# A change to a kernel

A Trainium2 kernel in raw Bass. Each change is traced through the code before it is run; then its result is given, and at the end why.

## The inputs

From the reference program:

~~~python
D_MODEL = 2048
BATCH = 1
SEQ = 256
DEPTH = 1
HY_WIDTH = D_MODEL // 2
HY_ORDER = 2
FILT_EMB = 33
FILT_BANDS = (FILT_EMB - 1) // 2
FILT_HIDDEN = 64
MIN_DECAY = math.log(1e-2) / 1.5
MAX_DECAY = math.log(1e-2) / 0.3
SG_CHUNK = 128
SG_GROUPS = 8
SG_WIDTH = D_MODEL // 2
SG_HEAD_DIM = SG_WIDTH // SG_GROUPS
N_HY_COLS = 3 * HY_WIDTH
N_SG_COLS = 2 * SG_WIDTH
N_GATE_COLS = 2 * D_MODEL
N_IN = N_HY_COLS + N_SG_COLS + N_GATE_COLS
N_EXPERT_GROUPS = 4
EXPERTS_PER_GROUP = 4
N_EXPERTS = N_EXPERT_GROUPS * EXPERTS_PER_GROUP
TOP_K_INNER = 2
D_EXPERT = D_MODEL // 4
EPS = 1e-6
kernel_name = 'hybrid_hyena_sgu_hmoe_encoder'
~~~

The reference program's inputs, by name, type and shape:

~~~text
x: float32 [1, 256, 2048]
g_mix: float32 [1, 2048]
w_in: float32 [1, 2048, 9216]
b_in: float32 [1, 9216]
conv_w: float32 [1, 3, 3072]
conv_b: float32 [1, 3072]
filt_w1: float32 [1, 33, 64]
filt_b1: float32 [1, 64]
filt_w2: float32 [1, 64, 64]
filt_b2: float32 [1, 64]
filt_w3: float32 [1, 64, 4096]
filt_freq: float32 [1, 64]
hy_skip: float32 [1, 2, 1024]
sg_ln_g: float32 [1, 1024]
sg_ln_b: float32 [1, 1024]
sg_w: float32 [1, 8, 128, 128]
sg_b: float32 [1, 8, 128]
w_hy_out: float32 [1, 1024, 2048]
w_sg_out: float32 [1, 1024, 2048]
w_out: float32 [1, 2048, 2048]
g_ffn: float32 [1, 2048]
w_rg: float32 [1, 2048, 4]
b_rg: float32 [1, 4]
w_re: float32 [1, 4, 2048, 4]
b_re: float32 [1, 4, 4]
w_gate: float32 [1, 16, 2048, 512]
w_up: float32 [1, 16, 2048, 512]
w_down: float32 [1, 16, 512, 2048]
g_final: float32 [2048]
~~~

## The kernel

This version passes the check below. Parts that the changes do not touch are left out, as marked.

~~~python
import math
from contextlib import ExitStack
import concourse.bass as bass
from concourse import mybir
F32 = mybir.dt.float32
F32R = mybir.dt.float32r
I32 = mybir.dt.int32
ACT = mybir.ActivationFunctionType
ALU = mybir.AluOpType
AX = mybir.AxisListType.X
P = 128
L = 256
TB = L // P
D = 2048
KD = D // P
W = D // 2
CT = W // P
N = 512
# ... lines 19 to 23 left out
GROUPS, PER = 4, 4
FE = D // 4
CAP = 128
EPS = 1e-6
UK = 2
RAW, SPLIT = 8, 4
# ... lines 30 to 35 stand in the diff
def static_le(value, bound):
    return isinstance(value, int) and value <= bound
def build(nc, x, w_in, w_hy_out, w_sg_out, w_out, w_gate, w_up, w_down, b_in, filt_w3, hy_skip,
          ln_g, ln_b, g_ffn, g_final, b_router,
# ... lines 40 to 42 left out
    with ctx:
        def sb(name, shape, dt=F32):
            return ctx.enter_context(nc.sbuf_tensor(name, shape, dt))
        def sem(name):
            return ctx.enter_context(nc.semaphore(name))
        def region(name, words, *layouts):
            made = []
            for layout in layouts:
                with ExitStack() as sub:
                    made.append([sub.enter_context(nc.sbuf_tensor(n, s, d)) for n, s, d in layout])
# ... lines 53 to 57 left out
        feat_hi = sb("feat_hi", [P, KD * L], F32R)
        feat_lo = sb("feat_lo", [P, KD * L], F32R)
        mid_hi = sb("mid_hi", [P, CT * L], F32R)
        mid_lo = sb("mid_lo", [P, CT * L], F32R)
        wide = sb("wide", [P, TB * D])
        ident = sb("ident", [P, P])
        before = sb("before", [P, P])
        ones = sb("ones", [P, P])
        slots = sb("slots", [P, CAP])
# ... lines 67 to 74 left out
        wr = sb("wr", [P, KD, 20])
        brt = sb("brt", [P, TB, 20])
        stat = sb("stat", [P, 64])
        var = sb("var", [P, 4, TB])
        rstd = sb("rstd", [P, 4, TB])
        minus_half = sb("minus_half", [P, TB])
        (x_tok,), (prod_y, k_resp), (zt, zpad), (x2_tok,) = region(
# ... lines 82 to 84 left out
            [("zt", [P, TB, N], F32), ("zpad", [P, 4, L + 2], F32)],
            [("x2_tok", [P, TB, D], F32)])
        (z_all, v_tok), (_, yhy_hi, yhy_lo), (gf_row, h_t), moe = region(
            "region_z", 4 * CT * L,
# ... lines 89 to 99 stand in the diff
             ("hp_skip", [1, N], F32)],
            [("lng", [P, W], F32), ("lnb", [P, W], F32), ("sgw", [P, 8, P], F32)],
            [("filt_a", [P, L], F32), ("filt_b", [P, L], F32), ("filt_c", [P, L], F32), ("w1s", [EMB, HID], F32),
             ("w2s", [HID, P], F32), ("zp", [EMB, L], F32)],
            [("gl_row", [P, D], F32)])
        filt_a, filt_b, filt_c, w1s, w2s, zp = filt_mem
        vt = z_all[:, 0]
# ... lines 107 to 116 stand in the diff
        rounds = sb("rounds", [P, 1], I32)
        bank = ctx.enter_context(nc.psum_tensor("bank", [P, 8, N], F32))
        ld = [sem(f"weights_loaded_{i}") for i in range(RAW)]
        hi_done, lo_done, unit_done = sem("hi_done"), sem("lo_done"), sem("unit_done")
        bias_in = [sem("bias_in_0"), sem("bias_in_1")]
# ... lines 122 to 130 stand in the diff
            "xr_lo", "xr_t", "y_out", "y_ready", "yg_hi", "yg_lo", "yhy_hi_s", "yhy_lo_s", "ysg", "ysg_hi", "ysg_lo",
            "ysg_t", "z_t", "zpad_ready", "zt_ready")}
        class Order:
            def __init__(self, eng, s):
                self.eng, self.s, self.base, self.k = eng, s, 0, 0
            def link(self, ins):
                ins.then_inc(self.s, 1)
                self.k += 1
                self.eng.wait_ge(self.s, self.base + self.k)
            def enter(self, base):
                self.base, self.k = base, 0
        feat_hi_k = feat_hi[:].rearrange("p (k t) -> p k t", k=KD)
        feat_lo_k = feat_lo[:].rearrange("p (k t) -> p k t", k=KD)
        mid_hi_k = mid_hi[:].rearrange("p (k t) -> p k t", k=CT)
# ... lines 145 to 152 stand in the diff
        vt_c = vt.rearrange("p (c t) -> p c t", c=CT)
        z_flat = z_all[:].rearrange("p r n -> p (r n)")
        def pair(c):
# ... lines 156 to 158 left out
        def _(sp):
            def load(idx8, u, src):
                n = 8 * idx8 + u - RAW + 1
                if not static_le(n, 0):
                    sp.wait_ge(lo_done, n)
                sp.dma_start(raw[:, u % RAW], src).then_inc(ld[u % RAW], 16)
            def rows(w):
# ... lines 166 to 169 left out
            def bias_chunk(k, col):
                sp.dma_start(bias[:, k], b_in[0:1, bass.ds(col, N)].partition_broadcast(P)).then_inc(bias_in[k], 16)
# ... lines 172 to 195 left out
            sp.wait_ge(S["ot_ready"], 5)
            for b in range(TB):
                sp.dma_start(x2_tok[:, b], x[0, b * P:(b + 1) * P]).then_inc(S["x_again"], 16)
# ... lines 199 to 201 left out
            def expert(i8, pos, e, kinds):
                for kind in kinds:
                    if kind in "gu":
                        w = (w_gate if kind == "g" else w_up)[0]
                        for u in range(8):
                            src = w[bass.ds(e, 1), u * UK * P:(u + 1) * UK * P, :].rearrange(
# ... lines 208 to 218 left out
            def group(i8, g):
                pos = expert(i8, 0, g * PER, "gu")
                for e in range(1, PER):
                    pos = expert(i8, pos, g * PER + e, "gu")
                    pos = expert(i8, pos, g * PER + e - 1, "d")
                assert expert(i8, pos, g * PER + PER - 1, "d") == 96
# ... lines 225 to 241 left out
                pool.tensor_tensor(rstd[:, n], var[:, n], minus_half[:], ALU.pow).then_inc(S["rstd_ready"], 1)
        @block.scalar
        def _(act):
# ... lines 245 to 251 left out
            def splits(i8, lo_, hi_, hooks={}):
                for u in range(lo_, hi_):
                    split_hi(i8, u)
                    for f in hooks.get(u, ()):
                        f()
# ... lines 257 to 323 left out
            def h3_load(o, h):
# ... lines 325 to 330 left out
                act.dma_start(hp_skip[:], hy_skip[0, bass.ds(o, 1), h * N:(h + 1) * N]).then_inc(S[f"h3_in_{h}"], 16)
# ... lines 332 to 337 left out
            def k_evac(s):
                act.wait_ge(S["k_mm"], s + 1)
                for q in range(2):
                    ins = nc.scalar.activation(k_resp[:, 2 * q:2 * q + 2], bank[:, 4 + 2 * q:6 + 2 * q], ACT.Copy)
                ins.then_inc(S["k_ready"], 1)
            def sigmoid(n):
                act.wait_ge(S["biased"], n + 5)
                nc.scalar.activation(sig[:], sig[:], ACT.Sigmoid).then_inc(S["sig_ready"], 1)
            def next_h3(s, o, h):
                act.wait_ge(S["hsd_ready"], s + 1)
                h3_load(o, h)
            h3_load(0, 0)
            with act.Fori(0, 2) as o:
# ... lines 351 to 357 left out
                act.wait_ge(S["hsd_ready"], 2 * o + 2)
                h3_load(1, 0)
            act.wait_ge(S["ot_ready"], 5)
            nc.scalar.activation(yhy_hi[:], vt, ACT.Copy).then_inc(S["yhy_hi_s"], 1)
            with act.Fori(0, 2) as o:
                splits(D8 + 3 * o, 0, 24, {
# ... lines 364 to 366 left out
            act.dma_start(gf_row[:], g_ffn.partition_broadcast(P)).then_inc(S["gf_in"], 16)
            act.wait_ge(S["h3_in_0"], 192)
            act.dma_start(gl_row[:], g_final.partition_broadcast(P)).then_inc(S["gl_in"], 16)
# ... lines 370 to 429 stand in the diff
                                     accum_out=stat[:, 20 + b:21 + b]).then_inc(S["sumsq3"], 1)
        @block.vector
        def _(dve):
            order = Order(dve, S["dve_order"])
            link = order.link
            V = nc.vector
            def splits(i8, lo_, hi_, hooks={}):
                for u in range(lo_, hi_):
                    dve.wait_ge(hi_done, 8 * i8 + u + 1)
                    V.tensor_tensor(w_lo[:, u % SPLIT], raw[:, u % RAW], w_hi[:, u % SPLIT],
                                    ALU.subtract).then_inc(lo_done, 1)
                    for f in hooks.get(u, ()):
                        f()
            def mean_square(n, src):
                V.tensor_scalar(var[:, n], src, 1.0 / D, EPS, ALU.mult, ALU.add).then_inc(S["var_ready"], 1)
            dve.wait_ge(S["sumsq"], TB)
            mean_square(0, stat[:, 0:2])
            for q in range(KD // 2):
                for j in range(2):
                    k = 2 * q + j
                    dve.wait_ge(S["xr_hi"], 2 * q + 2)
                    V.scalar_tensor_tensor(feat_lo_k[:, k], bank[:, 4 + q % 4, j * L:(j + 1) * L], g_mix[:, k:k + 1],
                                           feat_hi_k[:, k], ALU.mult, ALU.subtract).then_inc(S["xr_lo"], 1)
# ... lines 453 to 464 left out
            V.tensor_scalar(a2[:, 1], a2[:, 0], fvec[:, 3:4], None, ALU.mult).then_inc(S["a2_ready"], 1)
            def sg_add(c, par):
                dve.wait_ge(unit_done, 8 * (A8 + c) + 8)
                dve.wait_ge(bias_in[par], 16 * (c // 2 + 1))
                for b in range(TB):
                    ins = V.tensor_tensor(wide_t[:, b, c * N:(c + 1) * N], pair(par)[:, b], bias[:, par], ALU.add)
                ins.then_inc(S["biased"], 1)
# ... lines 472 to 474 left out
            def layer_norm():
                dve.wait_ge(S["gelu_done"], 4)
# ... lines 477 to 488 left out
                    V.tensor_tensor(v, v, lnb[:], ALU.add).then_inc(S["ln_done"], 1)
# ... lines 490 to 533 left out
            dve.sem_inc(S["ot_ready"], 1)
            dve.sem_inc(S["merged_ready"], 1)
            def h_evac(s, o, h):
                dve.wait_ge(S["filt_mm"], s + 1)
                dve.wait_ge(S[f"h3_in_{h}"], 64 * o + 64)
                link(V.tensor_tensor(prod_y[:, 0:2], bank[:, 4:6], dec[:], ALU.mult))
                link(V.tensor_tensor(prod_y[0:1, 0], prod_y[0:1, 0], hp_skip[:], ALU.add))
                V.tensor_tensor(prod_y[:, 2:4], bank[:, 6:8], dec[:], ALU.mult).then_inc(S["hsd_ready"], 1)
# ... lines 542 to 559 left out
            def gate_add(n, par, turn):
                dve.wait_ge(bias_in[par], 16 * (turn + 3))
                for b in range(TB):
                    ins = V.tensor_tensor(sig[:, b], bank[:, b], bias[:, par], ALU.add)
                ins.then_inc(S["biased"], 1)
            def merge(n, chunk, add):
                dve.wait_ge(S["sig_ready"], n + 1)
                dst = wide_t[:, :, bass.ds(chunk * N, N)]
                if add:
                    link(V.tensor_tensor(sig[:], bank[:, 2:4], sig[:], ALU.mult))
                    V.tensor_tensor(dst, dst, sig[:], ALU.add).then_inc(S["merged_ready"], 1)
                else:
                    V.tensor_tensor(dst, bank[:, 2:4], sig[:], ALU.mult).then_inc(S["merged_ready"], 1)
            def gate_done(i8, u):
                dve.wait_ge(unit_done, 8 * i8 + u)
            def turn(i8, n0, t0, o, add, extra):
                hooks = {}
# ... lines 577 to 593 left out
            k0 = order.base + order.k
# ... lines 595 to 607 left out
            V.tensor_tensor(yhy_lo[:], vt, yhy_hi[:], ALU.subtract).then_inc(S["yhy_lo_s"], 1)
            k0 = order.base + order.k
            per = 2
            with dve.Fori(0, 2) as o:
                order.enter(k0 + per * o)
                turn(D8 + 3 * o, 4 + 2 * o, 2 + o, o, True, {})
                assert order.k == per, order.k
            order.enter(k0 + 2 * per)
            for q in range(KD // 2):
                dve.wait_ge(S["m_hi"], q + 1)
                V.tensor_tensor(feat_lo[:, q * N:(q + 1) * N], bank[:, 4 + q % 4], feat_hi[:, q * N:(q + 1) * N],
# ... lines 619 to 647 stand in the diff
                return v.unsqueeze(2).to_broadcast([P, TB, 4])
            mg, m1, m2 = stat[:, 24:26], stat[:, 26:28], stat[:, 28:30]
            tie = stat[:, 30:32]
            def first_max(dst, vals, m):
                link(V.tensor_reduce(m, vals, AX, ALU.max))
                link(V.tensor_tensor(dst, vals, bc4(m), ALU.is_equal))
# ... lines 654 to 659 stand in the diff
            link(V.tensor_tensor(oh[:, 0], lg, bc4(mg), ALU.subtract))
            dve.sem_inc(S["r_log"], 1)
            dve.sem_inc(S["oh_ready"], 1)
            sel = lesel[:].rearrange("p b (g e) -> p b g e", g=GROUPS)
            for b in range(TB):
                link(V.tensor_tensor(sel[:, b], le[:, b], G1[:, b].unsqueeze(2).to_broadcast([P, 4, 4]), ALU.mult))
            link(V.tensor_reduce(le1, sel.rearrange("p b g e -> p b e g"), AX, ALU.add))
            first_max(E1, le1, m1)
            link(V.scalar_tensor_tensor(le2, E1, -3.0e38, le1, ALU.mult, ALU.add))
# ... lines 669 to 674 stand in the diff
            dve.wait_ge(S["r_exp2"], 1)
            t2, w1_, w2_ = stat[:, 16:18], stat[:, 34:36], stat[:, 36:38]
            link(V.tensor_scalar(w1_, t2, 1.0, None, ALU.add))
            link(V.tensor_tensor(w1_, w1_, psel, ALU.mult))
            link(V.reciprocal(w1_, w1_))
            link(V.tensor_tensor(w2_, w1_, t2, ALU.mult))
# ... lines 681 to 759 stand in the diff
            mean_square(3, stat[:, 20:22])
            dve.wait_ge(S["rstd_ready"], 4)
            for b in range(TB):
                V.scalar_tensor_tensor(wide_t[:, b], x2_tok[:, b], rstd[:, 3, b:b + 1], gl_row[:],
                                       ALU.mult, ALU.mult).then_inc(S["y_out"], 1)
        @block.tensor
        def _(pe):
            mm = nc.tensor.matmul
            def gemm(i8, u0, n, lhs, acc, hooks={}, rows=TB, start=True, stop=True, k0=0, kend=None):
                hi, lo = lhs
                for u in range(n):
                    pe.wait_ge(lo_done, 8 * i8 + u0 + u + 1)
                    s = (u0 + u) % SPLIT
                    for j in range(UK):
                        k = k0 + UK * u + j
                        first, last_k = start and u == 0 and j == 0, stop and u == n - 1 and j == UK - 1
                        for b in range(rows):
                            cols = slice(b * P, (b + 1) * P)
                            mm(acc[b], hi[:, k, cols], w_hi[:, s, j], start=first, stop=False)
                            mm(acc[b], hi[:, k, cols], w_lo[:, s, j], start=False, stop=False)
                            last = mm(acc[b], lo[:, k, cols], w_hi[:, s, j], start=False, stop=last_k)
                    last.then_inc(unit_done, 1)
                    for f in hooks.get(u0 + u, ()):
                        f()
                return last
            def acc(p):
                return [bank[:, 2 * p], bank[:, 2 * p + 1]]
            feat = (feat_hi_k, feat_lo_k)
# ... lines 788 to 792 left out
            for q in range(KD // 2):
                if q >= 4:
                    pe.wait_ge(S["xr_lo"], 2 * (q - 4) + 2)
                for j in range(2):
                    for b in range(TB):
                        k = 2 * q + j
                        last = nc.tensor.transpose(bank[:, 4 + q % 4, j * L + b * P:j * L + (b + 1) * P],
                                                   wide_t[:, b, k * P:(k + 1) * P], ident[:])
                last.then_inc(S["xr_t"], 1)
            pe.wait_ge(S["xr_lo"], KD)
            pe.wait_ge(S["filt_in"], 48)
            mm(bank[0:HID, 4, 0:L], w1s[:], zp[:], start=True, stop=True).then_inc(S["f_mm"], 1)
# ... lines 805 to 862 left out
            def transform(rhs_c, rhs_s):
                for f in range(4):
                    rhs = rhs_c if f < 2 else rhs_s
                    for b in range(TB):
                        last = mm(bank[:, 4 + f], dft_f[:, b, f * P:(f + 1) * P], rhs[b], start=b == 0, stop=b == TB - 1)
                return last
            def response(s):
                pe.wait_ge(S["hsd_ready"], s + 1)
                pe.wait_ge(S["tables_in"], 32)
                transform([prod_y[:, 0], prod_y[:, 1]], [prod_y[:, 2], prod_y[:, 3]]).then_inc(S["k_mm"], 1)
            def spectrum(s, h):
                pe.wait_ge(S["k_ready"], s + 1)
                v = [v_tok[:, b, h * N:(h + 1) * N] for b in range(TB)]
                transform(v, v).then_inc(S["u_mm"], 1)
            def inverse(s):
                pe.wait_ge(S["y_ready"], s + 1)
                for j in range(4):
                    for f in range(4):
                        last = mm(bank[:, 4 + j // 2, (j % 2) * L:(j % 2 + 1) * L], prod_y[:, f, j * P:(j + 1) * P],
                                  dft_i[:, f], start=f == 0, stop=f == 3)
                last.then_inc(S["inv_mm"], 1)
            def turn(i8, n0, o, proj, hooks):
                pe.wait_ge(S["biased"], n0 + 4)
                gemm(i8, 0, 8, feat, acc(0), hooks)
                pe.wait_ge(S["merged_ready"], n0 + 1)
# ... lines 888 to 890 left out
                pe.wait_ge(S["merged_ready"], n0 + 2)
# ... lines 892 to 906 left out
            with pe.Fori(0, 2) as o:
                turn(D8 + 3 * o, 4 + 2 * o, o, yhy, {})
            pe.wait_ge(S["merged_ready"], 9)
            for q in range(KD // 2):
                if q >= 4:
                    pe.wait_ge(S["m_lo"], q - 3)
                for j in range(2):
                    for b in range(TB):
                        k = 2 * q + j
                        last = nc.tensor.transpose(bank[:, 4 + q % 4, j * L + b * P:j * L + (b + 1) * P],
# ... lines 917 to 1016 stand in the diff
    t = np.linspace(0.0, 1.0, L, dtype=f32)[:, None]
    bands = np.linspace(1e-4, (EMB - 1) // 2 - 1, (EMB - 1) // 2, dtype=f32)
    w = (f32(2.0 * math.pi / L) * np.arange(L, dtype=f32))[:, None]
# ... lines 1020 to 1036 left out
def kernel(**inputs):
# ... lines 1038 to 1041 left out
    def cols(v, order=None):
# ... lines 1043 to 1073 left out
~~~

## The check

Each version is built for the chip and then run in the instruction-level simulator with its race detector on. The run must end, and the outputs must be finite and agree with the reference within bounds. A version can fail by a data race, a semaphore race, a deadlock, NaN or inf, wrong values, a read of memory that it has not written, or a refusal by the build. The simulator fills memory that was never written with NaN and refuses most reads of bytes that still belong to an earlier tile.

## Change 1, to the kernel above

~~~diff
--- before.py
+++ after.py
@@ -30,6 +30,7 @@
 MAGIC = 1.5 * 2.0 ** 23
 PI_HI = 6.28125
 PI_LO = 2.0 * math.pi - PI_HI
+GATHER_AT, GATHER_BANK = [81, 84, 87, 90], [3, 0, 1, 3]
 GATE_AT = [0] + [16 + 24 * e for e in range(PER - 1)]
 DOWN_AT = [32 + 24 * e for e in range(PER - 1)] + [88]
 A8, B8, C8, D8, E8, M8 = 0, 4, 10, 16, 22, 26
@@ -89,11 +90,11 @@
             [("z_all", [P, 3, CT * L], F32), ("v_tok", [P, TB, W], F32)],
             [("skip_v", [P, CT * L], F32), ("yhy_hi", [P, CT * L], F32R), ("yhy_lo", [P, CT * L], F32R)],
             [("gf_row", [P, D], F32), ("h_t", [P, KD, L], F32)],
-            [("sil", [P, N], F32), ("prod", [P, N], F32), ("perm", [P, TB, CAP], F32R),
-             ("perm_f", [P, TB, CAP], F32), ("perm_t", [P, TB * CAP], F32R), ("skip_m", [P, L], F32),
+            [("sil", [P, N], F32), ("prod", [P, N], F32), ("perm", [P, TB, CAP], F32),
+             ("perm_t", [P, TB * CAP], F32R), ("skip_m", [P, 2 * L], F32),
              ("y_hi", [P, D], F32R), ("y_lo", [P, D], F32R),
              ("act_hi", [P, 2, N], F32R), ("act_lo", [P, 2, N], F32R)])
-        sil, prod, perm, perm_f, perm_t, _, y_hi, y_lo, act_hi, act_lo = moe
+        sil, prod, perm, perm_t, _, y_hi, y_lo, act_hi, act_lo = moe
         (dft_f, dft_i, dec, w3s, hp_skip), (lng, lnb, sgw), filt_mem, (gl_row,) = region(
             "region_t", 8 * N,
             [("dft_f", [P, TB, N], F32), ("dft_i", [P, 4, L], F32), ("dec", [P, TB, N], F32), ("w3s", [P, N], F32),
@@ -107,10 +108,8 @@
         a2 = sb("a2", [P, 2, L])
         sig = sb("sig", [P, TB, N])
         oh = sb("oh", [P, 12, TB, 4])
-        posi = sb("posi", [P, 8, TB])
+        posi = sb("posi", [P, 9, TB])
         comb = sb("comb", [P, TB, 4])
-        comb_hi = sb("comb_hi", [P, TB, 4], F32R)
-        comb_lo = sb("comb_lo", [P, TB, 4], F32R)
         combg = sb("combg", [P, 4])
         lesel = sb("lesel", [P, TB, 16])
         logits = sb("logits", [P, TB, 20])
@@ -122,9 +121,9 @@
         S = {n: sem(n) for n in (
             "a2_ready", "act_hi_s", "act_lo_s", "act_order", "act_t", "biased", "comb_mm", "combg_s", "consts_in",
             "conv_done", "dve_order", "f_arg", "f_mm", "f_sin", "filt_in", "filt_mm", "ga_hi", "ga_lo", "ga_mm",
-            "gelu_done", "gf_in", "gl_in", "h3_in_0", "h3_in_1", "h_ev_act", "h_ev_dve", "h_hi_s", "h_lo_s", "h_ready", "h_tr",
-            "half_in", "hsd_ready", "inv_mm", "k_mm", "k_ready", "ln_done", "m_hi", "m_lo", "m_t", "merged_ready",
-            "mix_done", "moe_done", "oh_ready", "ot_ready", "out_done", "perm_r", "perm_ready", "perm_t_s",
+            "gelu_done", "gf_in", "gl_in", "h3_in_0", "h3_in_1", "h_ev_act", "h_ev_dve", "h_ready", "h_tr",
+            "h_norm", "half_in", "hsd_ready", "inv_mm", "k_mm", "k_ready", "ln_done", "m_hi", "m_lo", "m_t", "merged_ready",
+            "mix_done", "moe_done", "oh_ready", "ot_ready", "out_done", "perm_ready", "perm_t_s",
             "perm_tr", "pos_mm", "prod_done", "r_exp", "r_exp2", "r_log", "r_m12", "r_mm", "route_ready",
             "rstd_ready", "sc_add", "sc_mm", "sg_in", "sig_ready", "silu_done", "sumsq", "sumsq2", "sumsq3",
             "tables_in", "u_mm", "v_t", "var_ready", "vtok_ready", "x_again", "x_in", "x_mid", "xr", "xr_hi",
@@ -145,8 +144,6 @@
         mid_lo_k = mid_lo[:].rearrange("p (k t) -> p k t", k=CT)
         yhy_hi_k = yhy_hi[:].rearrange("p (k t) -> p k t", k=CT)
         yhy_lo_k = yhy_lo[:].rearrange("p (k t) -> p k t", k=CT)
-        h_hi = feat_hi[:].rearrange("p (b d) -> p b d", b=TB)
-        h_lo = feat_lo[:].rearrange("p (b d) -> p b d", b=TB)
         xg_hi = mid_hi[:].rearrange("p (k s) -> p k s", k=KD)
         xg_lo = mid_lo[:].rearrange("p (k s) -> p k s", k=KD)
         wide_t = wide[:].rearrange("p (b d) -> p b d", b=TB)
@@ -370,60 +367,84 @@
             for q in range(KD // 2):
                 act.wait_ge(S["m_t"], q + 1)
                 nc.scalar.activation(feat_hi[:, q * N:(q + 1) * N], bank[:, 4 + q % 4], ACT.Copy).then_inc(S["m_hi"], 1)
-            splits(E8, 0, 8)
-            with act.Fori(1, 4) as c:
-                splits(E8 + c, 0, 8)
-            act.wait_ge(S["x_mid"], 4)
+            def square(c):
+                act.wait_ge(S["x_mid"], c + 1)
+                for b in range(TB):
+                    nc.scalar.activation(sig[:, b], x2_tok[:, b, c * N:(c + 1) * N], ACT.Square,
+                                         accum_out=stat[:, 48 + 4 * b + c:49 + 4 * b + c]).then_inc(S["sumsq2"], 1)
+            def h_evac(c):
+                act.wait_ge(S["h_tr"], c + 1)
+                nc.scalar.activation(h_t[:, 4 * c:4 * c + 2].rearrange("p k t -> p (k t)"), bank[:, 4],
+                                     ACT.Copy).then_inc(S["h_ev_act"], 1)
+            hooks = {}
+            for c in range(3):
+                hooks[8 * c + 12] = [lambda c=c: square(c)]
+                hooks[8 * c + 15] = [lambda c=c: h_evac(c)]
+            splits(E8, 0, 32, hooks)
+            square(3)
+            h_evac(3)
+            act.wait_ge(S["rstd_ready"], 3)
+            act.wait_ge(S["h_tr"], 4)
             for b in range(TB):
-                nc.scalar.activation(wide_t[:, b], x2_tok[:, b], ACT.Square,
-                                     accum_out=stat[:, 4 + b:5 + b]).then_inc(S["sumsq2"], 1)
-            for b in range(TB):
-                act.wait_ge(S["h_ready"], b + 1)
-                nc.scalar.activation(h_hi[:, b], wide_t[:, b], ACT.Copy).then_inc(S["h_hi_s"], 1)
-            for q in range(0, KD // 2, 2):
-                act.wait_ge(S["h_tr"], q + 1)
-                nc.scalar.activation(h_t[:, 2 * q:2 * q + 2].rearrange("p k t -> p (k t)"), bank[:, 4 + q % 4],
-                                     ACT.Copy).then_inc(S["h_ev_act"], 1)
+                nc.scalar.activation(wide_t[:, b], wide_t[:, b], ACT.Copy,
+                                     scale=rstd[:, 2, b:b + 1]).then_inc(S["h_norm"], 1)
+            nc.scalar.activation(perm_t[:, 0:P], ident[:], ACT.Copy, scale=0.0)
+            nc.scalar.activation(perm_t[:, P:2 * P], ident[:], ACT.Copy, scale=0.0).then_inc(S["perm_t_s"], 1)
             act.wait_ge(S["r_log"], 1)
             nc.scalar.activation(oh[:, 1], oh[:, 0], ACT.Exp).then_inc(S["r_exp"], 1)
             act.wait_ge(S["r_m12"], 1)
             nc.scalar.activation(stat[:, 16:18], stat[:, 14:16], ACT.Exp).then_inc(S["r_exp2"], 1)
-            def group(i8, i, g):
-                act.wait_ge(S["perm_ready"], i + 1)
-                nc.scalar.activation(perm[:], perm_f[:], ACT.Copy).then_inc(S["perm_r"], 1)
-                act.wait_ge(S["perm_tr"], i + 1)
-                nc.scalar.activation(perm_t[:], bank[:, 3, 0:L], ACT.Copy).then_inc(S["perm_t_s"], 1)
-                for q in range(4):
-                    act.wait_ge(S["ga_mm"], 4 * i + q + 1)
-                    nc.scalar.activation(mid_hi[:, q * N:(q + 1) * N], bank[:, 4 + q], ACT.Copy).then_inc(S["ga_hi"], 1)
+            def gather_evac(n, q, src):
+                act.wait_ge(S["ga_mm"], 4 * n + q + 1)
+                nc.scalar.activation(mid_hi[:, q * N:(q + 1) * N], bank[:, src], ACT.Copy).then_inc(S["ga_hi"], 1)
+            def y_evac(q):
+                nc.scalar.activation(y_hi[:, q * N:(q + 1) * N], bank[:, 4 + q], ACT.Copy).then_inc(S["yg_hi"], 1)
+            for q in range(4):
+                gather_evac(0, q, 4 + q)
+            act.wait_ge(S["ga_lo"], 4)
+            y_evac(0)
+            y_evac(1)
+            def group(i8, i):
+                def y_evac_last(q):
+                    act.wait_ge(unit_done, 8 * i8 + (2 * q - 6))
+                    y_evac(q)
+                def y_evac_here(q):
+                    act.wait_ge(unit_done, 8 * i8 + (90 + 2 * q))
+                    y_evac(q)
+                def perm_evac():
+                    act.wait_ge(S["perm_tr"], i + 1)
+                    act.wait_ge(S["sc_mm"], 8 * i + 8)
+                    nc.scalar.activation(perm_t[:], bank[:, 3, 0:L], ACT.Copy).then_inc(S["perm_t_s"], 1)
                 def silu(e):
                     act.wait_ge(unit_done, 8 * i8 + GATE_AT[e] + 8)
                     if e:
                         act.wait_ge(S["prod_done"], PER * i + e)
+                    else:
+                        act.wait_ge(S["ga_lo"], 4 * i + 4)
                     nc.scalar.activation(sil[:], bank[:, 0], ACT.Silu).then_inc(S["silu_done"], 1)
                 def act_split_hi(e):
                     act.wait_ge(S["act_t"], PER * i + e + 1)
                     if e >= 2:
                         act.wait_ge(unit_done, 8 * i8 + DOWN_AT[e - 2] + 8)
                     nc.scalar.activation(act_hi[:, e % 2], bank[:, 2], ACT.Copy).then_inc(S["act_hi_s"], 1)
-                splits(i8, 0, 16, {11: [lambda: silu(0)]})
+                hooks = {1: [lambda: y_evac_last(2)], 3: [lambda: y_evac_last(3)], 11: [lambda: silu(0)],
+                         15: [perm_evac], 93: [lambda: y_evac_here(0)], 95: [lambda: y_evac_here(1)]}
                 for e in range(1, PER):
-                    p = 16 + 24 * (e - 1)
-                    hooks = {p + 11: [lambda e=e: act_split_hi(e - 1), lambda e=e: silu(e)]}
-                    if e == PER - 1:
-                        hooks[p + 23] = [lambda e=e: act_split_hi(e)]
-                    splits(i8, p, p + 24, hooks)
-                splits(i8, 88, 96)
+                    hooks[GATE_AT[e] + 11] = [lambda e=e: act_split_hi(e - 1), lambda e=e: silu(e)]
+                hooks[87] = [lambda: act_split_hi(PER - 1)]
                 for q in range(4):
-                    act.wait_ge(unit_done, 8 * i8 + 96)
-                    nc.scalar.activation(y_hi[:, q * N:(q + 1) * N], bank[:, 4 + q], ACT.Copy).then_inc(S["yg_hi"], 1)
+                    hooks.setdefault(GATHER_AT[q] + 4, []).append(lambda q=q: gather_evac(i + 1, q, GATHER_BANK[q]))
+                splits(i8, 0, 96, hooks)
             with act.Fori(0, GROUPS) as g:
-                group(M8 + 12 * g, g, g)
+                group(M8 + 12 * g, g)
             act.wait_ge(S["route_ready"], 1)
             more = act.value_load(rounds[0:1, 0:1], min_val=0, max_val=1)
             with act.If(more != 0):
                 with act.Fori(0, GROUPS) as g:
-                    group(M8 + 12 * GROUPS + 12 * g, GROUPS + g, g)
+                    group(M8 + 12 * GROUPS + 12 * g, GROUPS + g)
+            act.wait_ge(unit_done, more * (96 * GROUPS) + (8 * M8 + 96 * GROUPS))
+            y_evac(2)
+            y_evac(3)
             act.wait_ge(S["moe_done"], 1)
             for b in range(TB):
                 nc.scalar.activation(wide_t[:, b], x2_tok[:, b], ACT.Square,
@@ -619,29 +640,37 @@
                                 ALU.subtract).then_inc(S["m_lo"], 1)
             def residual(c):
                 dve.wait_ge(unit_done, 8 * (E8 + c) + 8)
-                if isinstance(c, int) and c == 0:
+                if c == 0:
                     dve.wait_ge(S["x_again"], 16 * TB)
-                dst = x2_tok[:, :, bass.ds(c * N, N)]
-                V.tensor_tensor(dst, bank[:, 0:2], dst, ALU.add).then_inc(S["x_mid"], 1)
-            splits(E8, 0, 8)
-            residual(0)
-            with dve.Fori(1, 4) as c:
-                splits(E8 + c, 0, 8)
-                residual(c)
-            dve.wait_ge(S["sumsq2"], TB)
+                    dve.wait_ge(S["gf_in"], 16)
+                cols = slice(c * N, (c + 1) * N)
+                dst = x2_tok[:, :, cols]
+                V.tensor_tensor(dst, bank[:, 2 * (c % 2):2 * (c % 2) + 2], dst, ALU.add).then_inc(S["x_mid"], 1)
+                dve.wait_ge(S["x_mid"], c + 1)
+                for b in range(TB):
+                    ins = V.tensor_tensor(wide_t[:, b, cols], x2_tok[:, b, cols], gf_row[:, cols], ALU.mult)
+                ins.then_inc(S["h_ready"], 1)
+            def h_evac(c):
+                dve.wait_ge(S["h_tr"], c + 1)
+                V.tensor_copy(h_t[:, 4 * c + 2:4 * c + 4].rearrange("p k t -> p (k t)"), bank[:, 5]
+                              ).then_inc(S["h_ev_dve"], 1)
+            hooks = {}
+            for c in range(3):
+                hooks[8 * c + 11] = [lambda c=c: residual(c)]
+                hooks[8 * c + 15] = [lambda c=c: h_evac(c)]
+            splits(E8, 0, 32, hooks)
+            residual(3)
+            h_evac(3)
+            dve.wait_ge(S["sumsq2"], 4 * TB)
+            link(V.tensor_reduce(stat[:, 4:6], stat[:, 48:56].rearrange("p (b c) -> p b c", b=TB), AX, ALU.add))
             mean_square(2, stat[:, 4:6])
+            link(V.memset(posi[:, 8], -1.0))
             dve.wait_ge(S["rstd_ready"], 3)
-            dve.wait_ge(S["gf_in"], 16)
+            dve.wait_ge(S["r_mm"], 1)
             for b in range(TB):
-                V.scalar_tensor_tensor(wide_t[:, b], x2_tok[:, b], rstd[:, 2, b:b + 1], gf_row[:],
-                                       ALU.mult, ALU.mult).then_inc(S["h_ready"], 1)
-            for q in range(1, KD // 2, 2):
-                dve.wait_ge(S["h_tr"], q + 1)
-                V.tensor_copy(h_t[:, 2 * q:2 * q + 2].rearrange("p k t -> p (k t)"), bank[:, 4 + q % 4]
-                              ).then_inc(S["h_ev_dve"], 1)
-            dve.wait_ge(S["r_mm"], TB)
-            for b in range(TB):
-                link(V.tensor_tensor(logits[:, b], bank[:, 2 + b, 0:20], brt[:, b], ALU.add))
+                ins = V.scalar_tensor_tensor(logits[:, b], bank[:, 6 + b, 0:20], rstd[:, 2, b:b + 1], brt[:, b],
+                                             ALU.mult, ALU.add)
+            link(ins)
             lg = logits[:, :, 0:4]
             le = logits[:, :, 4:20].rearrange("p b (g e) -> p b g e", g=GROUPS)
             def bc4(v):
@@ -654,6 +683,11 @@
                 link(V.tensor_tensor(dst, dst, rank[:], ALU.mult))
                 link(V.tensor_reduce(tie, dst, AX, ALU.max))
                 link(V.tensor_tensor(dst, dst, bc4(tie), ALU.is_equal))
+            def make_perm(i):
+                pv = posi[:, bass.ds(i, 1), :].rearrange("p i b -> p (i b)")
+                for b in range(TB):
+                    ins = V.tensor_scalar(perm[:, b], slots[:], pv[:, b:b + 1], None, ALU.is_equal)
+                ins.then_inc(S["perm_ready"], 1)
             G1 = oh[:, 2]
             E1, E2, le1, le2 = oh[:, 3], oh[:, 4], oh[:, 5], oh[:, 6]
             first_max(G1, lg, mg)
@@ -669,6 +703,18 @@
             first_max(E2, le2, m2)
             link(V.tensor_tensor(stat[:, 14:16], m2, m1, ALU.subtract))
             dve.sem_inc(S["r_m12"], 1)
+            dve.wait_ge(S["pos_mm"], 1)
+            pos = oh[:, 8]
+            for b in range(TB):
+                link(V.scalar_tensor_tensor(pos[:, b], bank[:, 2 + b, 32:36], 1.0, G1[:, b], ALU.add, ALU.mult))
+            for r in range(2):
+                for b in range(TB):
+                    link(V.tensor_scalar(posi[:, 4 * r:4 * r + 4, b], pos[:, b], 1.0 + CAP * r, None, ALU.subtract))
+            make_perm(0)
+            link(V.tensor_copy(oh[:, 9, 0], bank[:, 2, 64:68]))
+            link(V.tensor_reduce(stat[:, 40:41], oh[:, 9, 0], AX, ALU.max))
+            link(V.tensor_scalar(stat[:, 41:42], stat[:, 40:41], CAP + 0.5, None, ALU.is_gt))
+            link(V.tensor_copy(rounds[:], stat[:, 41:42]))
             dve.wait_ge(S["r_exp"], 1)
             psel = stat[:, 32:34]
             link(V.tensor_reduce(psel, oh[:, 1], AX, ALU.add))
@@ -681,79 +727,70 @@
             link(V.tensor_tensor(comb[:], E1, bc4(w1_), ALU.mult))
             link(V.tensor_tensor(oh[:, 7], E2, bc4(w2_), ALU.mult))
             link(V.tensor_tensor(comb[:], comb[:], oh[:, 7], ALU.add))
-            link(V.tensor_copy(comb_hi[:], comb[:]))
-            link(V.tensor_tensor(comb_lo[:], comb[:], comb_hi[:], ALU.subtract))
-            dve.wait_ge(S["pos_mm"], 1)
-            pos = oh[:, 8]
-            for b in range(TB):
-                link(V.scalar_tensor_tensor(pos[:, b], bank[:, 2 + b, 32:36], 1.0, G1[:, b], ALU.add, ALU.mult))
-            for r in range(2):
-                for b in range(TB):
-                    link(V.tensor_scalar(posi[:, 4 * r:4 * r + 4, b], pos[:, b], 1.0 + CAP * r, None, ALU.subtract))
-            link(V.tensor_copy(oh[:, 9, 0], bank[:, 2, 64:68]))
-            link(V.tensor_reduce(stat[:, 40:41], oh[:, 9, 0], AX, ALU.max))
-            link(V.tensor_scalar(stat[:, 41:42], stat[:, 40:41], CAP + 0.5, None, ALU.is_gt))
-            link(V.tensor_copy(rounds[:], stat[:, 41:42]))
             dve.sem_inc(S["route_ready"], 1)
-            for b in range(TB):
-                dve.wait_ge(S["h_hi_s"], b + 1)
-                V.tensor_tensor(h_lo[:, b], wide_t[:, b], h_hi[:, b], ALU.subtract).then_inc(S["h_lo_s"], 1)
-            def make_perm(i):
-                pv = posi[:, bass.ds(i, 1), :].rearrange("p i b -> p (i b)")
-                for b in range(TB):
-                    ins = V.tensor_scalar(perm_f[:, b], slots[:], pv[:, b:b + 1], None, ALU.is_equal)
-                    if b == 0:
-                        link(ins)
-                ins.then_inc(S["perm_ready"], 1)
-            def group(i8, i, g):
-                make_perm(i)
-                dve.wait_ge(S["comb_mm"], i + 1)
+            def gather_evac(n, q, src):
+                dve.wait_ge(S["ga_hi"], 4 * n + q + 1)
+                V.tensor_tensor(mid_lo[:, q * N:(q + 1) * N], bank[:, src], mid_hi[:, q * N:(q + 1) * N],
+                                ALU.subtract).then_inc(S["ga_lo"], 1)
+            def y_evac(n, q):
+                dve.wait_ge(S["yg_hi"], 4 * n + q + 1)
+                V.tensor_tensor(y_lo[:, q * N:(q + 1) * N], bank[:, 4 + q], y_hi[:, q * N:(q + 1) * N],
+                                ALU.subtract).then_inc(S["yg_lo"], 1)
+            def scatter_add(n, s, src):
+                dve.wait_ge(S["sc_mm"], 8 * n + s + 1)
+                dst = x2_tok[:, s % 2, (s // 2) * N:(s // 2 + 1) * N]
+                V.tensor_tensor(dst, bank[:, src], dst, ALU.add).then_inc(S["sc_add"], 1)
+            def combg_copy(n):
+                dve.wait_ge(S["comb_mm"], n + 1)
+                if not static_le(n, 0):
+                    dve.wait_ge(S["prod_done"], PER * n)
                 V.tensor_copy(combg[:], bank[:, 2, 0:4]).then_inc(S["combg_s"], 1)
-                for q in range(4):
-                    dve.wait_ge(S["ga_hi"], 4 * i + q + 1)
-                    V.tensor_tensor(mid_lo[:, q * N:(q + 1) * N], bank[:, 4 + q], mid_hi[:, q * N:(q + 1) * N],
-                                    ALU.subtract).then_inc(S["ga_lo"], 1)
-                dve.wait_ge(S["combg_s"], i + 1)
+            for q in range(4):
+                gather_evac(0, q, 4 + q)
+            combg_copy(0)
+            y_evac(0, 0)
+            y_evac(0, 1)
+            def group(i8, i):
                 def product(e):
                     dve.wait_ge(S["silu_done"], PER * i + e + 1)
                     dve.wait_ge(unit_done, 8 * i8 + GATE_AT[e] + 16)
                     if e:
                         dve.wait_ge(S["act_t"], PER * i + e)
+                    else:
+                        dve.wait_ge(S["combg_s"], i + 1)
                     V.scalar_tensor_tensor(prod[:], bank[:, 1], combg[:, e:e + 1], sil[:],
                                            ALU.mult, ALU.mult).then_inc(S["prod_done"], 1)
                 def act_split_lo(e):
                     dve.wait_ge(S["act_hi_s"], PER * i + e + 1)
                     V.tensor_tensor(act_lo[:, e % 2], bank[:, 2], act_hi[:, e % 2],
                                     ALU.subtract).then_inc(S["act_lo_s"], 1)
-                splits(i8, 0, 16)
+                def next_perm():
+                    dve.wait_ge(S["perm_tr"], i + 1)
+                    make_perm(i + 1)
+                hooks = {1: [lambda: y_evac(i, 2)], 3: [lambda: y_evac(i, 3)], 60: [next_perm],
+                         84: [lambda: combg_copy(i + 1)], 93: [lambda: y_evac(i + 1, 0)], 95: [lambda: y_evac(i + 1, 1)]}
+                for e in range(PER):
+                    hooks.setdefault(GATE_AT[e] + 19, []).append(lambda e=e: product(e))
                 for e in range(1, PER):
-                    p = 16 + 24 * (e - 1)
-                    hooks = {p + 3: [lambda e=e: product(e - 1)], p + 11: [lambda e=e: act_split_lo(e - 1)]}
-                    if e == PER - 1:
-                        hooks[p + 19] = [lambda e=e: product(e)]
-                        hooks[p + 23] = [lambda e=e: act_split_lo(e)]
-                    splits(i8, p, p + 24, hooks)
-                splits(i8, 88, 96)
+                    hooks.setdefault(GATE_AT[e] + 11, []).append(lambda e=e: act_split_lo(e - 1))
+                hooks[87] = [lambda: act_split_lo(PER - 1)]
                 for q in range(4):
-                    dve.wait_ge(S["yg_hi"], 4 * i + q + 1)
-                    V.tensor_tensor(y_lo[:, q * N:(q + 1) * N], bank[:, 4 + q], y_hi[:, q * N:(q + 1) * N],
-                                    ALU.subtract).then_inc(S["yg_lo"], 1)
+                    hooks.setdefault(GATHER_AT[q] + 4, []).append(lambda q=q: gather_evac(i + 1, q, GATHER_BANK[q]))
                 for s in range(8):
-                    b, q = s // 4, s % 4
-                    dve.wait_ge(S["sc_mm"], 8 * i + s + 1)
-                    dst = x2_tok[:, b, q * N:(q + 1) * N]
-                    V.tensor_tensor(dst, bank[:, s % 4], dst, ALU.add).then_inc(S["sc_add"], 1)
-                dve.wait_ge(S["sc_add"], 8 * i + 8)
-            k0 = order.base + order.k
+                    hooks.setdefault(s + 5, []).append(lambda s=s: scatter_add(i, s, 2 + s % 2))
+                splits(i8, 0, 96, hooks)
             with dve.Fori(0, GROUPS) as g:
-                order.enter(k0 + g)
-                group(M8 + 12 * g, g, g)
-                assert order.k == 1
+                group(M8 + 12 * g, g)
             more = dve.value_load(rounds[0:1, 0:1], min_val=0, max_val=1)
             with dve.If(more != 0):
                 with dve.Fori(0, GROUPS) as g:
-                    order.enter(k0 + GROUPS + g)
-                    group(M8 + 12 * GROUPS + 12 * g, GROUPS + g, g)
+                    group(M8 + 12 * GROUPS + 12 * g, GROUPS + g)
+            n = more * GROUPS + GROUPS
+            y_evac(n, 2)
+            y_evac(n, 3)
+            for s in range(8):
+                scatter_add(n, s, s % 4)
+            dve.wait_ge(S["sc_add"], 8 * n + 8)
             dve.wait_ge(S["gl_in"], 16)
             dve.sem_inc(S["moe_done"], 1)
             dve.wait_ge(S["sumsq3"], TB)
@@ -917,100 +954,141 @@
                                                    wide_t[:, b, k * P:(k + 1) * P], ident[:])
                 last.then_inc(S["m_t"], 1)
             pe.wait_ge(S["m_lo"], KD // 2)
-            gemm(E8, 0, 8, feat, acc(0))
-            with pe.Fori(1, 4) as c:
-                pe.wait_ge(S["x_mid"], c)
-                gemm(E8 + c, 0, 8, feat, acc(0))
-            pe.wait_ge(S["h_ready"], TB)
-            for q in range(KD // 2):
-                if q >= 4:
-                    pe.wait_ge(S["h_ev_dve" if q % 2 else "h_ev_act"], (q - 4) // 2 + 1)
-                for j in range(2):
+            def h_transpose(c):
+                pe.wait_ge(S["h_ready"], c + 1)
+                if c:
+                    pe.wait_ge(S["h_ev_act"], c)
+                    pe.wait_ge(S["h_ev_dve"], c)
+                for j in range(4):
                     for b in range(TB):
-                        k = 2 * q + j
-                        last = nc.tensor.transpose(bank[:, 4 + q % 4, j * L + b * P:j * L + (b + 1) * P],
+                        k = 4 * c + j
+                        last = nc.tensor.transpose(bank[:, 4 + j // 2, (j % 2) * L + b * P:(j % 2) * L + (b + 1) * P],
                                                    wide_t[:, b, k * P:(k + 1) * P], ident[:])
                 last.then_inc(S["h_tr"], 1)
-            pe.wait_ge(S["h_ev_act"], KD // 4)
-            pe.wait_ge(S["h_ev_dve"], KD // 4)
-            for b in range(TB):
-                for k in range(KD):
-                    last = mm(bank[:, 2 + b, 0:20], h_t[:, k, b * P:(b + 1) * P], wr[:, k], start=k == 0, stop=k == KD - 1)
-                last.then_inc(S["r_mm"], 1)
+            def router(c):
+                pe.wait_ge(S["h_ev_act"], c + 1)
+                pe.wait_ge(S["h_ev_dve"], c + 1)
+                for b in range(TB):
+                    for k in range(4 * c, 4 * c + 4):
+                        last = mm(bank[:, 6 + b, 0:20], h_t[:, k, b * P:(b + 1) * P], wr[:, k],
+                                  start=k == 0, stop=k == KD - 1)
+                return last
+            hooks = {}
+            for c in range(3):
+                hooks[8 * c + 12] = [lambda c=c: h_transpose(c)]
+                if c < 2:
+                    hooks[8 * c + 17] = [lambda c=c: router(c)]
+            for c in range(4):
+                if c >= 2:
+                    pe.wait_ge(S["x_mid"], c - 1)
+                gemm(E8, 8 * c, 8, feat, acc(c % 2), hooks)
+            router(2)
+            h_transpose(3)
+            router(3).then_inc(S["r_mm"], 1)
             pe.wait_ge(S["oh_ready"], 1)
             mm(bank[:, 2, 32:36], before[:], oh[:, 2, 0], start=True, stop=True)
             mm(bank[:, 3, 32:36], ones[:], oh[:, 2, 0], start=True, stop=False)
             mm(bank[:, 3, 32:36], before[:], oh[:, 2, 1], start=False, stop=True)
             mm(bank[:, 2, 64:68], ones[:], oh[:, 2, 0], start=True, stop=False)
             mm(bank[:, 2, 64:68], ones[:], oh[:, 2, 1], start=False, stop=True).then_inc(S["pos_mm"], 1)
+            def gather(n, q, dst):
+                for kk in range(4):
+                    k = 4 * q + kk
+                    for b in range(TB):
+                        last = mm(bank[:, dst, kk * CAP:(kk + 1) * CAP], wide_t[:, b, k * P:(k + 1) * P], perm[:, b],
+                                  start=b == 0, stop=b == TB - 1)
+                last.then_inc(S["ga_mm"], 1)
+            def comb_gather(n):
+                pe.wait_ge(S["perm_ready"], n + 1)
+                for b in range(TB):
+                    last = mm(bank[:, 2, 0:4], perm[:, b], comb[:, b], start=b == 0, stop=b == TB - 1)
+                last.then_inc(S["comb_mm"], 1)
+            def scatter(s, dst):
+                b, q = s % 2, s // 2
+                mm(bank[:, dst], perm_t[:, b * P:(b + 1) * P], y_hi[:, q * N:(q + 1) * N], start=True, stop=False)
+                mm(bank[:, dst], perm_t[:, b * P:(b + 1) * P], y_lo[:, q * N:(q + 1) * N], start=False,
+                   stop=True).then_inc(S["sc_mm"], 1)
+            pe.wait_ge(S["perm_ready"], 1)
+            pe.wait_ge(S["h_norm"], TB)
+            for q in range(4):
+                gather(0, q, 4 + q)
             pe.wait_ge(S["route_ready"], 1)
-            pe.wait_ge(S["h_lo_s"], TB)
-            def group(i8, i, g):
-                pe.wait_ge(S["perm_ready"], i + 1)
-                for b in range(TB):
-                    last = nc.tensor.transpose(bank[:, 3, b * P:(b + 1) * P], perm_f[:, b], ident[:])
-                last.then_inc(S["perm_tr"], 1)
-                pe.wait_ge(S["perm_r"], i + 1)
-                for b in range(TB):
-                    mm(bank[:, 2, 0:4], perm[:, b], comb_hi[:, b], start=b == 0, stop=False)
-                    last = mm(bank[:, 2, 0:4], perm[:, b], comb_lo[:, b], start=False, stop=b == TB - 1)
-                last.then_inc(S["comb_mm"], 1)
-                for q in range(4):
-                    for kk in range(4):
-                        k = 4 * q + kk
-                        dst = bank[:, 4 + q, kk * CAP:(kk + 1) * CAP]
-                        for b in range(TB):
-                            mm(dst, h_hi[:, b, k * P:(k + 1) * P], perm[:, b], start=b == 0, stop=False)
-                            last = mm(dst, h_lo[:, b, k * P:(k + 1) * P], perm[:, b], start=False, stop=b == TB - 1)
-                    last.then_inc(S["ga_mm"], 1)
-                pe.wait_ge(S["ga_lo"], 4 * i + 4)
-                pe.wait_ge(S["combg_s"], i + 1)
+            comb_gather(0)
+            def group(i8, i):
                 def gate(e):
                     if e:
                         pe.wait_ge(S["silu_done"], PER * i + e)
-                    gemm(i8, GATE_AT[e], 8, (xg_hi, xg_lo), [bank[:, 0]], rows=1)
+                    gemm(i8, GATE_AT[e], 8, (xg_hi, xg_lo), [bank[:, 0]], hooks, rows=1)
                 def up(e):
                     if e:
                         pe.wait_ge(S["prod_done"], PER * i + e)
-                    gemm(i8, GATE_AT[e] + 8, 8, (xg_hi, xg_lo), [bank[:, 1]], rows=1)
+                    gemm(i8, GATE_AT[e] + 8, 8, (xg_hi, xg_lo), [bank[:, 1]], hooks, rows=1)
                 def act_transpose(e):
                     pe.wait_ge(S["prod_done"], PER * i + e + 1)
                     if e:
                         pe.wait_ge(S["act_lo_s"], PER * i + e)
+                    else:
+                        pe.wait_ge(S["sc_add"], 8 * i + 8)
+                    if e == PER - 1:
+                        pe.wait_ge(S["combg_s"], i + 2)
                     for k in range(4):
                         last = nc.tensor.transpose(bank[:, 2, k * P:(k + 1) * P], prod[:, k * P:(k + 1) * P], ident[:])
                     last.then_inc(S["act_t"], 1)
-                def down(e, hooks={}):
+                def down(e):
                     pe.wait_ge(S["act_lo_s"], PER * i + e + 1)
                     for c in range(4):
                         gemm(i8, DOWN_AT[e] + 2 * c, 2,
                              (act_hi[:, e % 2].rearrange("p (k s) -> p k s", k=4),
                               act_lo[:, e % 2].rearrange("p (k s) -> p k s", k=4)),
                              [bank[:, 4 + c]], hooks, rows=1, start=e == 0, stop=e == PER - 1)
+                def scatter_last(s):
+                    if s % 2 == 0:
+                        pe.wait_ge(S["yg_lo"], 4 * i + s // 2 + 1)
+                    if s >= 2:
+                        pe.wait_ge(S["sc_add"], 8 * i + s - 1)
+                    scatter(s, 2 + s % 2)
+                def perm_transpose():
+                    pe.wait_ge(S["sc_add"], 8 * i + 8)
+                    for b in range(TB):
+                        last = nc.tensor.transpose(bank[:, 3, b * P:(b + 1) * P], perm[:, b], ident[:])
+                    last.then_inc(S["perm_tr"], 1)
+                def comb_next():
+                    pe.wait_ge(S["act_lo_s"], PER * i + PER - 1)
+                    comb_gather(i + 1)
+                def gather_next(q):
+                    pe.wait_ge(*((S["perm_t_s"], i + 2), (S["silu_done"], PER * i + PER),
+                                 (S["prod_done"], PER * i + PER), (S["ga_lo"], 4 * i + 5))[q])
+                    gather(i + 1, q, GATHER_BANK[q])
+                hooks = {s + 1: [lambda s=s: scatter_last(s)] for s in range(8)}
+                hooks[12] = [perm_transpose]
+                hooks[79] = [comb_next]
+                hooks[85] = [lambda: act_transpose(PER - 1)]
+                for q in range(4):
+                    hooks[GATHER_AT[q]] = [lambda q=q: gather_next(q)]
+                pe.wait_ge(S["ga_lo"], 4 * i + 4)
                 gate(0)
                 up(0)
                 for e in range(1, PER):
                     gate(e)
                     act_transpose(e - 1)
                     up(e)
-                    down(e - 1, {DOWN_AT[e - 1] + 5: [lambda e=e: act_transpose(e)]} if e == PER - 1 else {})
+                    down(e - 1)
                 down(PER - 1)
-                pe.wait_ge(S["perm_t_s"], i + 1)
-                pe.wait_ge(S["yg_lo"], 4 * i + 4)
-                for s in range(8):
-                    b, q = s // 4, s % 4
-                    if s >= 4:
-                        pe.wait_ge(S["sc_add"], 8 * i + s - 3)
-                    mm(bank[:, s % 4], perm_t[:, b * P:(b + 1) * P], y_hi[:, q * N:(q + 1) * N], start=True, stop=False)
-                    mm(bank[:, s % 4], perm_t[:, b * P:(b + 1) * P], y_lo[:, q * N:(q + 1) * N], start=False,
-                       stop=True).then_inc(S["sc_mm"], 1)
-                pe.wait_ge(S["sc_add"], 8 * i + 8)
+            pe.wait_ge(S["perm_t_s"], 1)
+            pe.wait_ge(S["combg_s"], 1)
             with pe.Fori(0, GROUPS) as g:
-                group(M8 + 12 * g, g, g)
+                group(M8 + 12 * g, g)
             more = pe.value_load(rounds[0:1, 0:1], min_val=0, max_val=1)
             with pe.If(more != 0):
                 with pe.Fori(0, GROUPS) as g:
-                    group(M8 + 12 * GROUPS + 12 * g, GROUPS + g, g)
+                    group(M8 + 12 * GROUPS + 12 * g, GROUPS + g)
+            n = more * GROUPS + GROUPS
+            for s in range(8):
+                if s % 2 == 0:
+                    pe.wait_ge(S["yg_lo"], 4 * n + s // 2 + 1)
+                if s >= 4:
+                    pe.wait_ge(S["sc_add"], 8 * n + s - 3)
+                scatter(s, s % 4)
 def tables():
     import numpy as np
     f32 = np.float32
~~~

### Trace

1. Diff in order.
 - Constants `GATHER_AT, GATHER_BANK`.
 - `moe` layout: `perm` F32, `perm_f` gone, `skip_m` 2*L.
 - `posi` 9 rows; `comb_hi/lo` gone.
 - Semaphores `h_hi_s`, `h_lo_s`, `perm_r` gone, `h_norm` new.
 - ACT: `square`, `h_evac`, in-place scaling of `wide_t`, zeroed `perm_t`, one hooked split run per group, tail evacuations.
 - DVE: `residual` also writes `wide_t`; perm is built one group ahead and scatter_add is moved one group on.
 - PE: E-phase alternates banks 0-1 and 2-3, router accumulates in 6 and 7, scatter lags one group, gather runs one group ahead.

2. Space. sil 512, prod 512, perm 256, perm_t 256 and skip_m 512 words make 2048. y_hi ends at 4096, y_lo at 6144, act_hi at 7168, act_lo at 8192 = `4 * CT * L`. The region is exactly full, as before. `posi` grows by 8 bytes. `gf_row` is words 0-2047 and `h_t` 2048-6143, so y_hi/y_lo lie on `h_t`, and perm/perm_t on `gf_row`.

3. Could zeroing `perm_t` overwrite `gf_row` while DVE multiplies? ACT first waits `S["h_tr"], 4`. PE gives that after `h_ready` 4, the last `gf_row` read. `perm` is written by DVE itself, after an `r_mm` wait that implies the same. Ordered.

4. E phase, c=0: DVE hook 11 waits unit_done 8*22+8 and reads banks 0-1. PE is in units 8-15 on banks 2-3. The gemm at c=2 waits x_mid 1, at c=3 x_mid 2. DVE residual(1) sits at hook 19, before unit 24. PE hook 12 waits h_ready 1. ACT hook 15 waits h_tr 1, given after PE unit 12. With SPLIT 4 the splitter at 15 needs about unit 11, so no cycle is visible; `split_hi` itself is left out. Router(0) at 17 needs evacuations from hook 15, and transpose(1) at 20 waits h_ev 1. Last trip: router(2), transpose(3), router(3). ACT h_evac(2) at 31 and h_evac(3) match counts 3 and 4.

5. Router accumulation: start only at k==0, stop at k==15, banks 6 and 7. The open groups are interleaved with gemms. The PSUM page makes a first matmul's clear cover its own bank only; banks 0-3 and the transposes' 4-5 are other banks. The partial sums survive.

6. Values: `wide_t` is x*gf unscaled; logits become `bank * rstd + brt`, the same product. stat columns 48+4b+c fill 48..55, DVE waits sumsq2 8, and the reduction is linked before `mean_square`. In-place scaling by ACT waits h_tr 4 and rstd_ready 3; PE gather waits `h_norm` 2.

7. `square` reuses `sig[:, b]`. Is the D phase still reading it? x_mid comes from DVE after all merges. Between trips, ACT's later hi_done feeds the DVE path to the next x_mid, so the writes are ordered too.

8. Operand types: gather uses `wide_t` and `perm`, both F32; comb_gather is F32 with F32; scatter is F32R with F32R, perm_t written as F32R by ACT. The perm transpose has F32 with F32 `ident`. PSUM is read by ACT and DVE only, and each DVE op has one PSUM input.

9. Start of MoE. gather(0,q) writes banks 4-7; bank 6-7 logits were read before perm_ready 1, bank 4-5 evacuations preceded router(3). ACT waits ga_lo 4 before y_evac(0), so DVE has left banks 4-5. y_hi columns 0-1023 overwrite `h_t` after the router. These placeholder y values are finite and multiply zero `perm_t`, so group 0 adds zeros.

10. Counts, group i. yg_hi: 2 at start, then last(2), last(3), here(0), here(1): 4i+3, 4i+4, 4i+5, 4i+6. DVE's `4 * n + q + 1` with n=i for q 2,3 and n=i+1 for q 0,1 matches. y_evac_last(2) waits 8*i8-2: at i=1 that is group 0's unit 94, the end of bank 6. At i=0 it is 206 of 208, satisfied. y_evac_here(0) waits 90, the end of bank 4.

11. Scatter s after unit s+1 waits yg_lo 4i+s//2+1 and sc_add 8i+s-1. s=0: bank 2, with i=0 covered by combg_s 1 and later by act_lo_s of down(3). s=1: bank 3, covered by ga_lo 4i+4. s=2 needs scatter_add(0), DVE hook 5, while PE has finished unit 3; reachable. s=7 needs sc_add 8i+6, DVE hook 10; PE is past unit 8. Hook 12 waits sc_add 8i+8, DVE hook 12; PE has consumed lo_done 13 by then. Reachable.

12. Is perm_t overwritten under a scatter? perm_evac waits perm_tr i+1 and sc_mm 8i+8. It stores perm(i), which group i+1 uses; gather_next(0) waits perm_t_s i+2. perm itself is replaced at DVE hook 60 after perm_tr i+1, PE's last reader of perm(i).

13. Second half: comb_next at 79 waits act_lo_s 4i+3 for bank 2 and perm_ready i+2. combg_copy at DVE 84 follows product(3) at 83. act_transpose(3) at PE 85 waits combg_s i+2. Gather banks: 81 bank 3 after perm_t_s; 84 bank 0 after silu_done 4i+4; 87 bank 1 after prod_done 4i+4; 90 bank 3 after ga_lo 4i+5, produced at DVE 85. mid_hi is rewritten after ga_mm 4i+5, past unit 79, the final use of xg. ACT 87 needs act_t from PE 85; PE 88 needs act_lo_s from DVE 87. No circular wait found.

14. Removed `dve.wait_ge(S["sc_add"], 8 * i + 8)`: does DVE reread x2_tok unordered in the next group? Its scatter_add waits sc_mm 8(i+1)+1, and PE issued that after waiting sc_add 8i+8. Covered through PE.

15. sil across groups: silu(0) waits ga_lo 4i+4, after product(3) in DVE order. prod: DVE passed act_hi_s of expert 3, hence act_t. Down(0) restarting banks 4-7 at unit 32 follows yg_lo 4i+4 from scatter s=6.

16. Tail, more=0: n=4, unit_done 592 = 208+384. For more=1: 976, n=8. PE scatters to banks 0..3 without waiting ga_lo 4n+4. s=0,1 follow yg_lo 4n+1 from DVE hook 93, after evacuations at 88 and 91 of banks 0 and 1. s=2,3 follow yg_lo 4n+2 from hook 95, after the bank 3 evacuation at 94. make_perm(8) reads posi row 8, memset to -1 and linked.

17. Names: DVE `h_evac` is redefined, but earlier calls were traced already. ACT, DVE and PE hook dictionaries show no overwritten keys: PE has 1-8, 12, 79, 81, 84, 85, 87, 90. Dropped semaphores have no remaining printed use. The order counters after the groups are not used again.

18. Forecast: no fault follows from the printed lines. The riskiest access is the tail scatter into banks 0, 1 and 3 right after gather evacuations, closed by `pe.wait_ge(S["yg_lo"], 4 * n + s // 2 + 1)` with DVE's hook order. Residual doubt rests on the left-out `split_hi` and on register expressions such as `more * GROUPS + GROUPS`. A pass is expected.

Verdict before the run: it passes the check (chance of passing: 82 in 100).

### Result

The version passed the check.

## Why change 1 passed

A near version failed with a data race:

~~~text
PsumBankConflict: PSUM bank conflict (core 0): Activation READ(bank) and the earlier DVE READ(bank) both use PSUM bank 4, partitions 0-31, and nothing orders them: the earlier instruction is DVE instruction #485 and engine Activation is only synchronized with DVE instructions through #472.
Prior Instruction I-5459 : DVE TensorTensor wait:S[ga_hi]>=1 out=[dt.float32r@mid_lo_set:[[2048, 128], [1, 512]]] in=[dt.float32@bank_set+2048:[[4096, 128], [1, 512]], dt.float32r@mid_hi_set:[[2048, 128], [1, 512]]] op=AluOpType.subtract  update:S[ga_lo]++1
[cut]
~~~

From that version to this one:

~~~diff
--- before.py
+++ after.py
@@ -402,4 +402,5 @@
             for q in range(4):
                 gather_evac(0, q, 4 + q)
+            act.wait_ge(S["ga_lo"], 4)
             y_evac(0)
             y_evac(1)
~~~

The easiest place to break is the hand-over before the group loop. PE's `gather(0, q, 4 + q)` puts the first gather in banks 4 to 7, and in `gather_evac(0, q, 4 + q)` both engines read each bank: ACT into `mid_hi`, then DVE into `mid_lo`. ACT then runs `y_evac(0)` and `y_evac(1)`, reading banks 4 and 5 again. ACT's own gather copies wait only on `ga_mm`, which says nothing about DVE's subtracts.

`act.wait_ge(S["ga_lo"], 4)` closes this: the fourth `ga_lo` increment comes from the last of DVE's four subtracts.

The near version lacks just that line. Its message pairs an Activation read of bank 4 with DVE TensorTensor I-5459, the subtract into `mid_lo` that waits `S[ga_hi]>=1`. ACT was synchronized only through DVE #472, and that subtract is DVE #485. The message does not print the ACT instruction; it is likely `y_evac(0)`.

The rule, from the message and the PSUM page, is that two engines may not touch one bank and quadrant at the same time, reads against reads included. The page measured this as an error with wrong read data on trn2, so the near version would be at risk there; not run.

Inside the loop, scatters wait `yg_lo` up to 4i+4 before `down(0)` refills banks 4 to 7, and `y_evac_here` waits for the units of `down(3)` that fill its bank.

The trace in hindsight. The forecast was right. Step 9 decided it, with "ACT waits ga_lo 4 before y_evac(0), so DVE has left banks 4-5", the line the near version lacks. Recounted: the region is 8192 words, the tail waits are 592 and 976, and the `yg_hi`, `sc_add` and `ga_lo` counts agree with the code. Step 18 ranked the tail scatter as riskiest; that spot is sound, but the run's evidence points to step 9's. Step 4 leaned on the left-out `split_hi`, and step 16 on register arithmetic such as `more * GROUPS + GROUPS`. The pass settles the build and the path this input takes; the printed text does not show whether the `more != 0` branch ran.

To carry over. When a change makes one engine read a PSUM bank again ahead of a loop, check that it waits for the other engine's last read of that bank, since a wait on the producing matmul does not cover another reader.
